# A change to a kernel

A Trainium2 kernel in Tile. Each change is traced through the code before it is run; then its result is given, and at the end why.

## The inputs

From the reference program:

~~~python
D_MODEL = 1024
BATCH = 1
SEQ = 1024
DEPTH = 1
DEC_BATCH = 1
DEC_SEQ = 32
PAST_LEN = 128
CHUNK = 64
MIX_WIDTH = D_MODEL
SB_WIDTH = MIX_WIDTH // 2
SB_HEADS = 8
SB_HEAD_DIM = SB_WIDTH // SB_HEADS
SB_BLOCK = 128
SB_SCALE = SB_HEAD_DIM ** -0.5
GLA_WIDTH = MIX_WIDTH - SB_WIDTH
GLA_HEADS = 4
GLA_KEY_WIDTH = GLA_WIDTH // 2
GLA_HEAD_K = GLA_KEY_WIDTH // GLA_HEADS
GLA_HEAD_V = GLA_WIDTH // GLA_HEADS
GLA_SCALE = GLA_HEAD_K ** -0.5
GATE_RANK = 16
GATE_TAU = 16.0
D_FF = ((8 * D_MODEL // 3 + 127) // 128) * 128
IN_WIDTH = 3 * SB_WIDTH + 2 * GLA_KEY_WIDTH + 2 * GLA_WIDTH + GATE_RANK
EPS = 1e-6
kernel_name = 'hymba_stickbreak_gla_macaron_stream_step'
_drawn_inputs = setup_inputs
def setup_inputs(seed: int = 0) -> dict:
    key = jax.random.key(seed)
    ks = jax.random.split(key, 32)
    def nrm(k, shape, scale):
        return jax.random.normal(k, shape, jnp.float32) * scale
    def gain(k, n):
        return 1.0 + nrm(k, (DEPTH, n), 0.05)
    return {
        'x_prompt': nrm(ks[0], (BATCH, SEQ, D_MODEL), 1.0),
        'x_sample': nrm(ks[1], (DEC_BATCH, DEC_SEQ, D_MODEL), 1.0),
        'cache_sb_k': nrm(ks[2], (DEPTH, DEC_BATCH, PAST_LEN, SB_HEADS, SB_HEAD_DIM), 1.0),
        'cache_sb_v': nrm(ks[3], (DEPTH, DEC_BATCH, PAST_LEN, SB_HEADS, SB_HEAD_DIM), 1.0),
        'state_gla': nrm(ks[4], (DEPTH, DEC_BATCH, GLA_HEADS, GLA_HEAD_K, GLA_HEAD_V), 0.5),
        'g_ffn1': gain(ks[5], D_MODEL),
        'w_ffn1_gate': nrm(ks[6], (DEPTH, D_MODEL, D_FF), D_MODEL ** -0.5),
        'w_ffn1_up': nrm(ks[7], (DEPTH, D_MODEL, D_FF), D_MODEL ** -0.5),
        'w_ffn1_down': nrm(ks[8], (DEPTH, D_FF, D_MODEL), D_FF ** -0.5),
        'g_mix': gain(ks[9], D_MODEL),
        'w_in': nrm(ks[10], (DEPTH, D_MODEL, IN_WIDTH), D_MODEL ** -0.5),
        'w_gate_up': nrm(ks[11], (DEPTH, GATE_RANK, GLA_KEY_WIDTH), GATE_RANK ** -0.5),
        'b_gate': nrm(ks[12], (DEPTH, GLA_KEY_WIDTH), 0.1),
        'g_q': gain(ks[13], SB_HEAD_DIM),
        'g_k': gain(ks[14], SB_HEAD_DIM),
        'g_sb_out': gain(ks[15], SB_HEAD_DIM),
        'g_gla_out': gain(ks[16], GLA_HEAD_V),
        'w_out': nrm(ks[17], (DEPTH, MIX_WIDTH, D_MODEL), MIX_WIDTH ** -0.5),
        'g_ffn2': gain(ks[18], D_MODEL),
        'w_ffn2_gate': nrm(ks[19], (DEPTH, D_MODEL, D_FF), D_MODEL ** -0.5),
        'w_ffn2_up': nrm(ks[20], (DEPTH, D_MODEL, D_FF), D_MODEL ** -0.5),
        'w_ffn2_down': nrm(ks[21], (DEPTH, D_FF, D_MODEL), D_FF ** -0.5),
        'g_final': gain(ks[22], D_MODEL),
    }
def setup_inputs(seed=0):
    import zlib
    import numpy as np
    out = dict(_drawn_inputs(seed))
    spreads = {}
    factors = {'g_q': 4.388, 'g_gla_out': 3.283, 'g_ffn2': 3.679}
    for name, (base, spread) in spreads.items():
        noise = np.random.default_rng([zlib.crc32(name.encode()), seed]).standard_normal(out[name].shape)
        drawn = base * np.exp(spread * noise) if base else spread * noise
        out[name] = __import__('jax').numpy.asarray(drawn.astype(out[name].dtype))
    for name, factor in factors.items():
        out[name] = (out[name] * factor).astype(out[name].dtype)
    return out
~~~

## The kernel

This version passes the check below. Parts that the changes do not touch are left out, as marked.

~~~python
from contextlib import ExitStack
import numpy as np
import concourse.bass as bass
import concourse.tile as tile
from concourse import mybir
F32 = mybir.dt.float32
F32R = mybir.dt.float32r
BF16 = mybir.dt.bfloat16
AF = mybir.ActivationFunctionType
ALU = mybir.AluOpType
PSUM = bass.MemoryType.PSUM
P = 128
D = 1024
KT = 8
FT = 22
SEQ = 1024
DEC = 32
PAST = 128
NB = SEQ // P
NR = SEQ + DEC
CW = 352
NCH = 3
EPS = 1e-6
def cs(c):
    return slice(c * CW, (c + 1) * CW)
class Ctx:
    pass
def load_split(S, src, hi_pool, tag, pool=False):
# ... lines 29 to 34 left out
def split_to(S, hi, lo, src, pool=False):
# ... lines 36 to 45 left out
def newton(S, t, y, v):
    nc = S.nc
    nc.vector.scalar_tensor_tensor(t, v, S.eps, t, op0=ALU.add, op1=ALU.mult)
    nc.vector.scalar_tensor_tensor(y, t, -3.0, y, op0=ALU.add, op1=ALU.mult)
def norm_stat(S, c, pe):
    nc = S.nc
    st = S.ps.tile([P, CW], F32, name="st", tag="acc")
    acc = None
    for d in range(KT):
        sq = S.tmp.tile([P, CW], F32, name="sq", tag="sqx", bufs=2)
# ... lines 56 to 64 left out
        nc.tensor.matmul(st, S.ones_d, acc, start=True, stop=True)
    y = S.tmp.tile([P, CW], F32, name="rs_y", tag="rsy", bufs=1)
    t = S.tmp.tile([P, CW], F32, name="rs_t", tag="rst", bufs=1)
    nc.scalar.activation(y, st, AF.Abs_reciprocal_sqrt, bias=S.eps)
# ... lines 69 to 71 left out
def norm_h(S, c, g, pe=False):
# ... lines 73 to 79 left out
def ffn(S, wg, wu, wd, after, first=None, norms={}):
# ... lines 81 to 105 left out
    def down_group(f0, n, last):
# ... lines 107 to 113 left out
        def one(d, c):
# ... lines 115 to 119 left out
            xs = S.x[d][:, cs(c)]
# ... lines 121 to 133 left out
    for gi, n in enumerate(GROUPS):
        for i in range(n):
            up_tile(f)
            f += 1
            if pend is not None:
# ... lines 139 to 142 left out
def run(items, filler=()):
    total, cost = sum(w for w, _ in items), sum(c for c, _ in filler)
    filler = list(filler)
    done = spent = n = 0
    for w, fn in items:
        fn()
        done += w
        while n < len(filler) and spent * total < cost * done:
            filler[n][1]()
            spent += filler[n][0]
            n += 1
    for _, fn in filler[n:]:
        fn()
def proj(S, src, cb):
    nc = S.nc
    hold = {}
    def one(c, k):
        def go():
            if "w" not in hold:
                hold["w"] = load_split(S, src, S.wp, "w", True)
            if k == 0:
                hold[c] = S.ps.tile([P, CW], F32, name="pj", tag="acc")
            mm3(nc, hold[c], hold["w"], slice(k * P, k * P + P), S.h[k], cs(c), k == 0, k == KT - 1)
            if k == KT - 1:
                cb(c, hold.pop(c))
        return 3, go
# ... lines 169 to 205 stand in the diff
        def go():
            ps = S.ptr.tile([P, 4, P], F32, name="tr", tag="tr")
            for b in range(4):
                nc.tensor.transpose(ps[:, b], src()[:, (b0 + b) * P : (b0 + b + 1) * P], S.ident)
            put(b0, P, ps)
        return 3, go
    def last():
        ps = S.ptr.tile([P, 4, P], F32, name="tr", tag="tr")
        nc.tensor.transpose(ps[:DEC, 0], src()[:, SEQ:NR], S.ident)
        put(NB, DEC, ps[:DEC, 0:1])
    return [four(0), four(4), (1, last)]
HS = [slice(0, 64), slice(64, 128)]
def gla_lowrank(S, A, G):
    nc = S.nc
    raw = S.tmp.tile([P, KT, 16], F32, name="lrw", bufs=1)
    nc.sync.dma_start(raw, A["wlr"])
    w = S.tmp.tile([P, KT, 32], F32R, name="lrw2", bufs=1)
    split_to(S, w[:, :, 0:16], w[:, :, 16:32], raw)
    G.lr = S.x[3][0:32]
    def one(c):
        def go():
            ps = S.ps.tile([P, CW], F32, name="plr", tag="acc")
            for k in range(KT):
                for a in range(2):
                    nc.tensor.matmul(ps[:32], w[:, k], S.h[k][:, a, cs(c)], start=(k == 0 and a == 0), stop=(k == KT - 1 and a == 1))
            nc.scalar.activation(G.lr[:, cs(c)], ps[:32], AF.Copy)
        return 16, go
    return [one(c) for c in range(NCH)]
def gla_qk(S, A, hp):
    nc = S.nc
    qg, kg = S.x[4 + 2 * hp], S.x[5 + 2 * hp]
    q = proj(S, A["win"][12 + hp], lambda c, ps: nc.scalar.activation(qg[:, cs(c)], ps, AF.Copy, scale=0.125))
    k = proj(S, A["win"][14 + hp], lambda c, ps: nc.vector.tensor_copy(kg[:, cs(c)], ps))
    return q, k
def gla_v(S, A, hp, vs):
    nc = S.nc
    def put(h):
        def cb(c, ps):
            if c == 0:
                vs.append(S.stage.tile([P, NR], F32, name="vs", tag="kf" if h == 0 else "vf"))
            nc.scalar.activation(vs[h][:, cs(c)], ps, AF.Copy)
        return cb
    return [proj(S, A["win"][16 + 2 * hp + h], put(h)) for h in range(2)]
def gla_items(S, A, G, hp, vs):
    nc = S.nc
    qg, kg = S.x[4 + 2 * hp], S.x[5 + 2 * hp]
    E = lambda name: G.e.tile([P, NR], F32, name=name, tag="E")
    items = []
    T = Ctx()
    T.X = {}
    def logits(c):
        def go():
            if c == 0:
                T.B = G.one.tile([P, NR], F32, name="B", tag="B")
                T.a = E("absl")
            ps = S.pst.tile([P, CW], F32, name="plg", tag="st")
            nc.tensor.matmul(ps, G.wgu[:, hp * P : hp * P + P], G.lr[:, cs(c)], start=True, stop=True)
            nc.scalar.activation(T.a[:, cs(c)], ps, AF.Abs, bias=G.bg[:, hp : hp + 1])
            nc.vector.tensor_scalar(T.B[:, cs(c)], ps, G.bg[:, hp : hp + 1], 0.0, op0=ALU.add, op1=ALU.min)
            if c == NCH - 1:
                nc.scalar.activation(T.a, T.a, AF.Exp, scale=-1.0)
                nc.scalar.activation(T.a, T.a, AF.Ln, bias=1.0)
                nc.vector.tensor_sub(T.B, T.B, T.a)
                nc.vector.tensor_tensor_scan(T.B, G.reset, T.B, 0.0, op0=ALU.mult, op1=ALU.add)
                T.M = {6: level_operand(6), 5: level_operand(5)}
        return go
    def clear():
        T.AT = [G.one.tile([P, NB + 1, P], F32, name=f"AT{h}", tag=f"AT{h}") for h in range(2)]
        for h in range(2):
            nc.gpsimd.memset(T.AT[h], 0.0)
    blk = lambda t, n, half: t[:, :n].rearrange("p (b two h) -> p b two h", two=2, h=half)
    def level_operand(lv):
        half = 1 << lv
        n = SEQ if lv >= 5 else NR
        M = E("M")
        b4, m4, q4, k4 = (blk(t, n, half) for t in (T.B, M, qg, kg))
        ref = b4[:, :, 0, half - 1 : half].broadcast_to([P, n // (2 * half), half])
        nc.vector.tensor_sub(m4[:, :, 1], b4[:, :, 1], ref)
        nc.vector.tensor_sub(m4[:, :, 0], ref, b4[:, :, 0])
        nc.scalar.activation(M[:, :n], M[:, :n], AF.Exp, scale=1.0 / 16)
        nc.vector.tensor_mul(m4[:, :, 0], m4[:, :, 0], k4[:, :, 0])
        nc.vector.tensor_mul(m4[:, :, 1], m4[:, :, 1], q4[:, :, 1])
        return M
# ... lines 289 to 318 stand in the diff
        mask = G.masks[:rows, mask, :w]
        if lv is not None:
# ... lines 321 to 335 stand in the diff
                elif lv == 3:
                    products(1)
                else:
                    products(0)
                    carry()
        return go
    def products(lv):
        pr = E("pr")
        n = NR
        if lv is None:
            nc.vector.tensor_mul(pr, qg, kg)
        elif lv == 1:
            m4 = blk(T.M[1], NR, 2)
            for i in range(2):
                o = pr[:, i * NR // 2 : (i + 1) * NR // 2].rearrange("p (b t) -> p b t", t=2)
                nc.vector.tensor_mul(o, m4[:, :, 1], m4[:, :, 0, i : i + 1].broadcast_to([P, NR // 4, 2]))
        else:
            n = NR // 2
            b4, q4, k4 = (blk(t, NR, 1) for t in (T.B, qg, kg))
            o = pr[:, :n].unsqueeze(2)
            nc.vector.tensor_sub(o, b4[:, :, 1], b4[:, :, 0])
            nc.scalar.activation(pr[:, :n], pr[:, :n], AF.Exp, scale=1.0 / 16)
            nc.vector.tensor_mul(o, o, q4[:, :, 1])
            nc.vector.tensor_mul(o, o, k4[:, :, 0])
        T.X[lv] = []
        for h in range(2):
            x = G.e.tile([P, NR], F32R, name="X", tag="E")
            split_to(S, x[HS[h], :n], x[HS[1 - h], :n], pr[HS[h], :n])
            T.X[lv].append(x)
    def sums(lv, h, c0, n, b0, nb, mask):
        def go():
            ps = S.pz.tile([P, 512], F32, name="sm", tag="z")
            nc.tensor.matmul(ps[:, :n], G.ones, T.X[lv][h][:, c0 : c0 + n], start=True, stop=True)
            rows = P if b0 < NB else DEC
            src = ps[:rows, :n].rearrange("p (b t) -> p b t", b=nb)
            if lv is not None:
                src = src.rearrange("p b (g t) -> p b g t", t=1 << lv)
            put(h, b0, nb, lv, mask, src)
# ... lines 374 to 380 left out
    def carry():
        qe, kb = E("qe"), E("kb")
        T.qe, T.kb = qe, kb
        for n0, n1, w in ((0, SEQ, P), (SEQ, NR, DEC)):
            bv = T.B[:, n0:n1].rearrange("p (b t) -> p b t", t=w)
            nc.vector.tensor_sub(kb[:, n0:n1].rearrange("p (b t) -> p b t", t=w), bv[:, :, w - 1 : w].broadcast_to([P, (n1 - n0) // w, w]), bv)
        nc.scalar.activation(kb, kb, AF.Exp, scale=1.0 / 16)
        nc.vector.tensor_mul(kb, kb, kg)
        nc.scalar.activation(qe, T.B, AF.Exp, scale=1.0 / 16)
        nc.vector.tensor_mul(qe, qe, qg)
        T.dec = G.one.tile([P, NB + 1], F32, name="dec", tag="dec")
        nc.scalar.activation(T.dec[:, :NB].unsqueeze(2), T.B[:, :SEQ].rearrange("p (b t) -> p b t", t=P)[:, :, P - 1 : P], AF.Exp, scale=1.0 / 16)
        nc.scalar.activation(T.dec[:, NB : NB + 1], T.B[:, NR - 1 : NR], AF.Exp, scale=1.0 / 16)
        T.kr = G.one.tile([P, NB + 1, P], F32, name="kr", tag="kr")
        T.st = [None] * (NB + 1)
        T.s0 = G.st.tile([P, P], F32, name="s0", tag="S")
        nc.sync.dma_start(T.s0, A["state"][hp])
    T.vr = None
    def put_v(h):
        def put(b0, rows, ps):
            if T.vr is None:
                T.vr = G.one.tile([P, NB + 1, 2, P], F32, name="vr", tag="vr")
            nc.scalar.activation(T.vr[:rows, b0 : b0 + ps.shape[1], h], ps, AF.Copy)
        return put
    def state(b):
        def go():
            rows = P if b < NB else DEC
            ps = S.pav.tile([P, 2, P], F32, name="ps_s", tag="av")
            nc.tensor.matmul(ps, T.kr[:rows, b], T.vr[:rows, b], start=True, stop=True)
            new = G.st.tile([P, P], F32, name="Sn", tag="S")
            for h in range(2):
                if b == 0:
                    nc.vector.tensor_copy(new[HS[h]], ps[HS[h], h])
                else:
                    old = T.st[b - 1] if b < NB else T.s0
                    nc.vector.scalar_tensor_tensor(new[HS[h]], old[HS[h]], T.dec[HS[h], b : b + 1], ps[HS[h], h], op0=ALU.mult, op1=ALU.add)
            T.st[b] = new
# ... lines 418 to 436 stand in the diff
    items += [(0, lambda: products(None))] + [(1, logits(c)) for c in range(NCH)] + [(0, clear)]
    vt = [rows_of(S, lambda h=h: vs[h], put_v(h)) for h in range(2)]
    early = hp == 1
# ... lines 440 to 454 stand in the diff
    T = Ctx()
    q = T.q = S.x[p]
    T.k = T.v = None
# ... lines 458 to 502 stand in the diff
    return T, fill
def sb_operands(S, A, T, p):
    nc = S.nc
    q, k, v = T.q, T.k, T.v
    T.qh, T.ql, T.ks = ([S.att.tile([P, NR], F32R, name=n, tag=n) for _ in range(2)] for n in ("qh", "ql", "ks"))
    if p > 0:
        split_to(S, T.qh[1], T.ql[1], q)
        for t in (T.qh, T.ql):
            for h in range(2):
                nc.sync.dma_start(t[0][HS[h]].bitcast(F32), t[1][HS[0]].bitcast(F32))
            nc.sync.dma_start(t[1][HS[0]].bitcast(F32), t[1][HS[1]].bitcast(F32))
        a, b = T.ks
        nc.scalar.activation(a, k, AF.Copy)
        nc.sync.dma_start(b[HS[0]].bitcast(F32), a[HS[1]].bitcast(F32))
        nc.vector.tensor_sub(b[HS[1]], k[HS[1]], a[HS[1]].bitcast(F32))
        nc.vector.tensor_sub(a[HS[1]], k[HS[0]], a[HS[0]].bitcast(F32))
    else:
        for h in range(2):
            a, b = HS[h], HS[1 - h]
# ... lines 522 to 526 left out
    T.vs = None
    def put(dst, src):
        d4 = dst.rearrange("p b (f d) -> p b f d", d=64)
        split_to(S, d4[:, :, 0::3], d4[:, :, 1:3], src.rearrange("p b (h d) -> p b h d", d=64))
    def put_rows(b0, rows, ps):
        if T.vs is None:
            T.vs = S.att.tile([P, NB + 1, 2 * P], F32R, name="vs", tag="vs", bufs=1)
        put(T.vs[:rows, b0 : b0 + ps.shape[1]], ps)
    T.kc = S.att.tile([P, 2, PAST], F32R, name="kc", tag="kc", bufs=1)
    T.vc = S.att.tile([P, 1, 2 * P], F32R, name="vc", tag="vc", bufs=1)
    ck = S.tmp.tile([P, PAST], F32, name="ck", tag="ck", bufs=1)
    nc.sync.dma_start(ck, A["ck"][p])
    for h in range(2):
        split_to(S, T.kc[HS[h], h], T.kc[HS[1 - h], h], ck[HS[h]])
    cv = S.tmp.tile([P, P], F32, name="cv", tag="cv", bufs=1)
    nc.sync.dma_start(cv, A["cv"][p])
    put(T.vc, cv.unsqueeze(1))
    return rows_of(S, lambda: v, put_rows)
def av_sum(S, out, av, h):
    nc = S.nc
    a, b = slice(64 * h, 64 * h + 64), slice(64 - 64 * h, 128 - 64 * h)
    n = av.shape[-1]
    t = S.tmp.tile([P, 256], F32, name="avt", tag="avt")
    nc.scalar.activation(t[a, :n], av[b], AF.Copy)
    nc.vector.tensor_add(out, t[a, :n], av[a])
class Block:
    def __init__(self, S, T, p, h, i):
        self.S, self.T, self.p, self.h, self.i = S, T, p, h, i
    def scores(self):
        S, T, h, i = self.S, self.T, self.h, self.i
        nc = S.nc
        L = (i + 1) * P
        qs = slice(i * P, L)
        f = S.big.tile([P, NR], F32, name="f", tag="f")
        w = S.big.tile([P, NR], F32, name="w", tag="b")
        nc.gpsimd.memset(f[:, L : L + 1], 1.0)
        n = L if L <= 512 else L // 2
        for s0 in range(0, L, n):
            z = S.pz.tile([P, 512], F32, name="z", tag="z")
            last = s0 + n == L
            nc.tensor.matmul(z[:, :n], T.qh[h][:, qs], T.ks[h][:, s0 : s0 + n], start=True, stop=False)
# ... lines 568 to 575 stand in the diff
        self.w = w
    def turn(self, k0):
        S, T, i = self.S, self.T, self.i
        j = i // 2
        if i % 2 == 0 and k0 == 0:
            T.wt[self.h, j] = [S.wt.tile([P, 4, 2, 256], F32R, name="wt", tag="wt") for _ in range((2 * j + 5) // 4)]
        n4 = min(4, i + 1 - k0)
        ps = S.ptr.tile([P, 4, P], F32, name="tr", tag="tr")
        for b in range(n4):
            S.nc.tensor.transpose(ps[:, b], self.w[:, (k0 + b) * P : (k0 + b + 1) * P], S.ident)
# ... lines 586 to 588 left out
    def values(self):
        S, T, h, j = self.S, self.T, self.h, self.i // 2
        wt = T.wt.pop((h, j))
        av = S.pav.tile([P, 256], F32, name="av", tag="av")
        nk = 2 * j + 2
        for kb in range(nk):
            o = P if kb == nk - 1 else 0
            for a in range(2):
                S.nc.tensor.matmul(av[:, o:], T.vs[:, kb, h * P : h * P + P], wt[kb // 4][:, kb % 4, a, o:], start=kb == 0 and a == 0, stop=kb == nk - 1 and a == 1)
        av_sum(S, S.x[self.p][HS[h], j * 256 : j * 256 + 256], av, h)
class Sample:
    W = PAST + DEC
    def __init__(self, S, T, p):
        self.S, self.T, self.p = S, T, p
    def scores(self):
        S, T, W = self.S, self.T, self.W
        nc = S.nc
        z = S.pz.tile([P, 512], F32, name="zs", tag="z")
        f = S.tmp.tile([DEC, 2, W + 1], F32, name="fs", tag="fs", bufs=1)
        w = self.w = S.tmp.tile([DEC, 2, W], F32, name="ws", tag="ws", bufs=1)
        nc.gpsimd.memset(f[:, :, W : W + 1], 1.0)
        zv = z[:DEC, : 2 * W].rearrange("p (h s) -> p h s", h=2)
        for h in range(2):
            qh, ql, kn = T.qh[h][:, SEQ:NR], T.ql[h][:, SEQ:NR], T.ks[h][:, SEQ:NR]
            nc.tensor.matmul(zv[:, h, :PAST], qh, T.kc[:, h], start=True, stop=False)
            nc.tensor.matmul(zv[:, h, :PAST], ql, T.kc[:, h], start=False, stop=True)
            nc.tensor.matmul(zv[:, h, PAST:], qh, kn, start=True, stop=False)
# ... lines 616 to 624 stand in the diff
    def turn(self):
        S, w = self.S, self.w
        nc = S.nc
        ps = S.ptr.tile([P, 4, P], F32, name="tr", tag="tr")
        for h in range(2):
            nc.tensor.transpose(ps[:, 0, h * DEC : h * DEC + DEC], w[:, h, :PAST], S.ident[:DEC, :DEC])
            nc.tensor.transpose(ps[:DEC, 1, h * DEC : h * DEC + DEC], w[:, h, PAST:], S.ident[:DEC, :DEC])
        self.wc = S.tmp.tile([P, 2, 2 * DEC], F32R, name="wc", tag="wc", bufs=1)
        self.wn = S.tmp.tile([DEC, 2, 2 * DEC], F32R, name="wn", tag="wn", bufs=1)
        split_to(S, self.wc[:, 0], self.wc[:, 1], ps[:, 0, : 2 * DEC])
        split_to(S, self.wn[:, 0], self.wn[:, 1], ps[:DEC, 1, : 2 * DEC])
    def values(self):
        S, T = self.S, self.T
        nc = S.nc
        av = S.pav.tile([P, 256], F32, name="avs", tag="av")
        for h in range(2):
            o = av[:, h * DEC : h * DEC + DEC]
            hc, hw = slice(h * P, h * P + P), slice(h * DEC, h * DEC + DEC)
            for a in range(2):
                nc.tensor.matmul(o, T.vc[:, 0, hc], self.wc[:, a, hw], start=a == 0, stop=False)
            for a in range(2):
                nc.tensor.matmul(o, T.vs[:DEC, NB, hc], self.wn[:, a, hw], start=False, stop=a == 1)
            av_sum(S, S.x[self.p][HS[h], SEQ:NR], o, h)
def sb_items(S, A, T, p, vt):
    T.wt = {}
    blocks = [Block(S, T, p, h, i) for h in range(2) for i in range(NB)]
    sm = Sample(S, T, p)
    items = [(1, blocks[0].scores)] + vt[:1] + [(1, blocks[1].scores)] + vt[1:]
# ... lines 653 to 672 left out
def out_group(S, parts, d, c):
    nc = S.nc
    ps = S.ps.tile([P, CW], F32, name="po", tag="acc")
    n = 4 * len(parts)
    for m in range(n):
        slabs, k0 = parts[m // 4]
        o = (m % 4) * 256 + (d % 2) * P
        mm3(nc, ps, slabs(d // 2), slice(o, o + P), S.h[k0 + m % 4], cs(c), m == 0, m == n - 1)
    xs = S.x[d][:, cs(c)]
    nc.vector.tensor_add(xs, xs, ps)
def body(tc, A):
    nc = tc.nc
    S = Ctx()
    S.nc = nc
    S.tc = tc
    def opener(es):
        return lambda name, bufs=1, **k: es.enter_context(tc.tile_pool(name=name, bufs=bufs, reuse_waits="tile", **k))
    xs = A["xs"]
    with ExitStack() as top:
        pool = opener(top)
        const = pool("const")
        S.eps = const.tile([P, 1], F32, name="eps")
        nc.vector.memset(S.eps, EPS)
        first = const.tile([P, 1], F32, name="first")
        nc.scalar.activation(first, S.eps, AF.Abs_reciprocal_sqrt)
        S.ones_d = const.tile([P, P], F32, name="ones_d")
        nc.vector.memset(S.ones_d, 1.0 / D)
        gains = const.tile([P, 4, KT], F32, name="gains")
        consts = const.tile([P, 3, P], F32, name="consts")
        S.ident, S.ones64 = consts[:, 0], consts[:, 1]
        S.identb = const.tile([P, P], BF16, name="identb")
        S.maskb = const.tile([P, P], BF16, name="maskb")
# ... lines 705 to 710 stand in the diff
            S.x.append(xp.tile([P, NR], F32, name=f"x{d}"))
            nc.sync.dma_start(S.x[d][:, cs(0)], A["x"][d][:, cs(0)])
        nc.sync.dma_start(gains, A["gains"])
        nc.vector.tensor_scalar_mul(gains, gains, -0.5)
        hp = pool("hp")
        S.h = [hp.tile([P, 2, NR], F32R, name=f"h{d}") for d in range(KT)]
        S.raw = pool("raw", 2)
        S.wp = pool("wp", 2)
        def ffn_pools(es):
# ... lines 720 to 722 left out
            S.tmp = pool("tmp", 2)
            S.ps = pool("psf", 8, space=PSUM)
        with ExitStack() as es:
            ffn_pools(es)
            for c in range(NCH):
                for d in range(KT if c else 0):
                    nc.sync.dma_start(S.x[d][:, cs(c)], A["x"][d][:, cs(c)])
                norm_h(S, c, gains[:, 0], c > 0)
                if c == 0:
# ... lines 732 to 738 stand in the diff
                norm_h(S, c, gains[:, 1], False)
                for d in (4, 5, 3, 6, 7, 0, 1, 2):
                    nc.sync.dma_start(xs[d][:, cs(c)], S.x[d][:, cs(c)])
            G = Ctx()
            lr = gla_lowrank(S, A, G)
            ffn(S, A["w1g"], A["w1u"], A["w1d"], mix_norm, first)
            q0, k0 = gla_qk(S, A, 0)
            run(q0[0])
            mix_norm(NCH - 1)
            run(k0[0] + lr[0:1] + q0[1] + k0[1] + lr[1:2] + q0[2] + k0[2] + lr[2:3])
        with ExitStack() as es:
            pool = opener(es)
            S.stage = pool("stage", side="right")
            S.tmp = pool("tmp2", 2, side="right")
            S.ps = pool("psa", 2, space=PSUM)
            S.pz = pool("psz", 2, space=PSUM)
            S.ptr = pool("pst", 2, space=PSUM)
            S.pav = pool("psv", 1, space=PSUM)
            S.pst = pool("psn", 1, space=PSUM)
            with ExitStack() as eg:
                pool = opener(eg)
                G.e, G.small, G.one, G.st = pool("ge", 5), pool("gs"), pool("g1"), pool("gst", NB + 2)
                S.big = pool("gbig", 1)
                S.nbuf = None
                G.reset = G.small.tile([P, NR], F32, name="reset")
# ... lines 764 to 768 left out
                G.bg = G.small.tile([P, 2], F32, name="bg")
                nc.sync.dma_start(G.bg, A["bg"])
                G.ones = G.small.tile([P, P], F32R, name="ones")
                nc.scalar.activation(G.ones, S.ones128, AF.Copy, scale=float(P))
                vs0, vs1 = [], []
# ... lines 774 to 783 stand in the diff
                        t = S.tmp.tile([P, CW], F32, name="rs", tag="sq")
                        o = S.x[4 + h][:, cs(c)]
                        if h < 2:
                            o = S.tmp.tile([P, CW], F32, name="oc", tag="oc", bufs=1)
                            nc.sync.dma_start(o, A["os"][h][:, cs(c)])
                        nc.scalar.activation(t, ps, AF.Sigmoid)
# ... lines 790 to 793 left out
                    return flat(proj(S, A["win"][20 + h], cb))
            with ExitStack() as eg:
                pool = opener(eg)
                S.att, S.big, S.wt = pool("att", 2), pool("big", 2), pool("wt", 3)
                fills = [gate(2), gate(0), gate(1) + gate(3)]
# ... lines 799 to 811 stand in the diff
                        fill = fill + fills[p]
                    else:
                        for c in range(NCH):
                            for k in (6, 7, 4, 5):
                                hi, lo = S.h[k][:, 0, cs(c)], S.h[k][:, 1, cs(c)]
                                o = S.x[k][:, cs(c)]
                                if k < 6:
                                    o = lo.bitcast(F32)
                                    nc.sync.dma_start(o, A["os"][k - 4][:, cs(c)])
# ... lines 821 to 828 stand in the diff
                        def ready(k):
                            split_to(S, S.h[k][:, 0], S.h[k][:, 1], S.x[k], True)
                            nc.sync.dma_start(S.x[k], xs[k])
                        fill = [(12, lambda d=d, c=c: out_group(S, [(slab_a, 4)], d, c)) for ds in ((6, 7), (4, 5), (0, 1, 2)) for c in range(NCH) for d in ds]
# ... lines 833 to 846 stand in the diff
                run(prev)
                split_to(S, S.h[3][:, 0], S.h[3][:, 1], S.x[3], True)
                nc.sync.dma_start(S.x[3], xs[3])
        with ExitStack() as es:
            ffn_pools(es)
            slabs_b = [load_split(S, A["wo"][4 + j], S.wd, "wd") for j in range(4)]
            for c in range(NCH):
                for d in range(KT):
                    out_group(S, ([(slab_a, 4)] if d == 3 else []) + [(lambda j: slabs_b[j], 0)], d, c)
                    if c and d == 1:
                        norm_h(S, c - 1, gains[:, 2])
            def final(c):
                r = norm_stat(S, c, False)
                for d in range(KT):
                    t = S.x[d][:, cs(c)]
                    nc.scalar.activation(t, t, AF.Copy, scale=gains[:, 3, d : d + 1])
# ... lines 863 to 866 left out
            ffn(S, A["w2g"], A["w2u"], A["w2d"], final, norms={0: lambda: norm_h(S, NCH - 1, gains[:, 2])})
            final(NCH - 1)
def constants():
    i = np.arange(P)
    ident = np.eye(P, dtype=np.float32)
    ones64 = np.where(i[:, None] // 64 == i[None, :] // 64, 1.0 / 64, 0.0)
    causal = np.where(i[None, :] >= i[:, None], -1e30, 0.0)
    consts = np.stack([ident, ones64, causal], 1).astype(np.float32)
    reset = np.ones((P, NR), np.float32)
    reset[:, ::P] = 0.0
    s, t = i[:, None], i[None, :]
    masks = [(s >> (lv + 1) == t >> (lv + 1)) & ((s >> lv) % 2 == 0) & ((t >> lv) % 2 == 1) for lv in range(5)]
# ... lines 879 to 881 left out
def layouts(i):
    c = np.ascontiguousarray
    rows = lambda p, s: np.concatenate([p.reshape(SEQ, -1), s.reshape(DEC, -1)], 0)
# ... lines 885 to 905 left out
    two = lambda v: np.concatenate([v[0], v[0]])
# ... lines 907 to 913 left out
def kernel(**inputs):
# ... lines 915 to 918 left out
    A = {n: nc.dram_tensor(n, a.shape, mybir.dt.from_np(a.dtype), kind="ExternalInput").ap() for n, a in arrays.items()}
    for n, s in _OUTS.items():
        A[n] = nc.dram_tensor(n + "_out", s, F32, kind="ExternalOutput").ap()
    A["xs"] = nc.dram_tensor("x_spill", (KT, P, NR), F32, kind="Internal").ap()
    A["os"] = nc.dram_tensor("o_spill", (2, P, NR), F32, kind="Internal").ap()
# ... lines 924 to 940 left out
~~~

## The check

Each version is built for the chip and then run in the instruction-level simulator with its race detector on. The run must end, and the outputs must be finite and agree with the reference within bounds. A version can fail by a data race, a semaphore race, a deadlock, NaN or inf, wrong values, a read of memory that it has not written, or a refusal by the build. The simulator fills memory that was never written with NaN and refuses most reads of bytes that still belong to an earlier tile. Tile gives a tile its slot at its first write; tiles of one tag take their slots in the order in which the code first writes them, while other ready work may be reordered; a deadlock over slots is found when the kernel is built. The race detector takes semaphore waits and drains, with what follows from them, as order. Queue order serves between TensorE's matmuls and transposes, except in the row-tile case below; on another engine it does not order a compute instruction's write after an earlier compute instruction's read, whatever the distance. It also counts as data races, when nothing orders them, two engines on one PSUM bank and 32-partition quadrant, reads included; two matmuls from different row tiles of one tiling mode into one bank and quadrant; and two Pool instructions in which different Q7 cores both read or both write the same 16 partitions, the cores being counted from each operand's start partition. A wait on an engine's compute instruction covers its earlier compute instructions. Most reads of SBUF or PSUM bytes last written under another tensor's name are refused, padding included.

## Change 1, to the kernel above

~~~diff
--- before.py
+++ after.py
@@ -169,37 +169,49 @@
     return [[one(c, k) for k in range(KT)] for c in range(NCH)]
 def flat(lists):
     return [x for y in lists for x in y]
+def rsqrt(S, st, groups):
+    nc = S.nc
+    n = groups * (NB + 1)
+    v = S.tmp.tile([P, n], F32, name="nv", tag="nv")
+    nc.gpsimd.memset(v, 1.0)
+    nc.vector.tensor_scalar_add(v[:, : n - groups], st[:, : n - groups], EPS)
+    nc.vector.tensor_scalar_add(v[:DEC, n - groups :], st[:DEC, n - groups : n], EPS)
+    r = S.tmp.tile([P, NB + 1, groups], F32, name="nr", tag="nr", bufs=4)
+    nc.gpsimd.tensor_tensor(r.rearrange("p b g -> p (b g)"), v, S.mhalf[:, :n], op=ALU.pow)
+    return r
+def means(S, sq, ones, groups):
+    nc = S.nc
+    st = S.pst.tile([P, CW], F32, name="st", tag="st")
+    for b in range(NB + 1):
+        n = P if b < NB else DEC
+        nc.tensor.matmul(st[:n, groups * b : groups * b + groups], sq[:, b * P : b * P + n], ones[:, :: P // groups], start=True, stop=True)
+    return rsqrt(S, st, groups)
 class Norm:
-    def __init__(self, S, t, ones, g, tag="f"):
-        self.tag, self.also = tag, None
-        self.S, self.t, self.ones, self.g, self.v = S, t, ones, g, None
-    def stat(self, c):
-        def go():
-            S, nc, t = self.S, self.S.nc, self.t
-            if self.v is None:
-                self.v = S.nbuf[0] if S.nbuf else S.big.tile([P, NR], F32, name="nv", tag=self.tag)
-            sq = S.tmp.tile([P, CW], F32, name="sq", tag="sq")
-            nc.scalar.activation(sq, t[:, cs(c)], AF.Square)
-            st = S.pst.tile([P, CW], F32, name="st", tag="st")
-            nc.tensor.matmul(st, self.ones, sq, start=True, stop=True)
-            nc.vector.tensor_copy(self.v[:, cs(c)], st)
-            if c == NCH - 1:
-                self.finish()
-        return 4, go
-    def finish(self):
-        S, nc, t, v = self.S, self.S.nc, self.t, self.v
-        y = S.nbuf[1] if S.nbuf else S.big.tile([P, NR], F32, name="ny", tag="b")
-        nc.scalar.activation(y, v, AF.Abs_reciprocal_sqrt, bias=S.eps)
-        if self.also:
-            self.also()
-        for c in range(NCH):
-            r = S.tmp.tile([P, CW], F32, name="nt", tag="sq")
-            yc = y[:, cs(c)]
-            nc.gpsimd.tensor_mul(r, yc, yc)
-            newton(S, r, yc, v[:, cs(c)])
-            nc.vector.scalar_tensor_tensor(t[:, cs(c)], t[:, cs(c)], self.g, yc, op0=ALU.mult, op1=ALU.mult)
-    def stats(self):
-        return [self.stat(c) for c in range(NCH)]
+    def __init__(self, S, t, ones, groups, g, tag="f"):
+        self.S, self.t, self.ones, self.groups, self.g, self.tag = S, t, ones, groups, g, tag
+    def stat(self):
+        S = self.S
+        sq = square_buf(S, self.tag)
+        S.nc.scalar.activation(sq, self.t, AF.Square)
+        self.r = means(S, sq, self.ones, self.groups)
+    def apply(self):
+        S, nc, t = self.S, self.S.nc, self.t
+        for b0, nb in ((0, 4), (4, 4), (NB, 1)):
+            ps = S.ptr.tile([P, 4, P], F32, name="tr", tag="tr")
+            rows = P if b0 < NB else DEC
+            for b in range(nb):
+                r = self.r[:rows, b0 + b].unsqueeze(2).broadcast_to([rows, self.groups, P // self.groups])
+                nc.tensor.transpose(ps[:, b, :rows], r, S.ident[:rows, :rows])
+            w = nb * P if b0 < NB else DEC
+            tb = t[:, b0 * P : b0 * P + w]
+            nc.vector.scalar_tensor_tensor(tb, tb, self.g, ps.rearrange("p b t -> p (b t)")[:, :w], op0=ALU.mult, op1=ALU.mult)
+    def parts(self):
+        return [(4, self.stat), (4, self.apply)]
+def square_buf(S, tag):
+    if S.nbuf:
+        S.nbuf.append(S.nbuf.pop(0))
+        return S.nbuf[-1]
+    return S.big.tile([P, NR], F32, name="sqb", tag=tag)
 def rows_of(S, src, put):
     nc = S.nc
     def four(b0):
@@ -289,30 +301,28 @@
     def ahead(lv):
         if lv >= 0:
             T.M[lv] = level_operand(lv)
-    def level6(h):
-        def go():
-            M, AT = T.M[6], T.AT[h]
-            ps = S.pz.tile([P, 512], F32, name="g6", tag="z")
-            for b in range(NB):
-                o = b * P
-                nc.tensor.matmul(ps[:64, b * 64 : b * 64 + 64], M[HS[h], o : o + 64], M[HS[h], o + 64 : o + P], start=True, stop=True)
-            nc.scalar.activation(AT[0:64, 0:NB, 64:P], ps[:64].rearrange("p (b t) -> p b t", b=NB), AF.Copy)
-            if h == 1:
-                ahead(4)
-        return go
-    def level5(h):
-        def go():
-            M, AT = T.M[5], T.AT[h]
-            ps = S.pz.tile([P, 512], F32, name="g5", tag="z")
-            for b in range(2 * NB):
-                o = b * 64
-                nc.tensor.matmul(ps[:32, b * 32 : b * 32 + 32], M[HS[h], o : o + 32], M[HS[h], o + 32 : o + 64], start=True, stop=True)
-            p4 = ps[:32].rearrange("p (b two t) -> p b two t", two=2, t=32)
-            nc.scalar.activation(AT[0:32, 0:NB, 32:64], p4[:, :, 0], AF.Copy)
-            nc.scalar.activation(AT[64:96, 0:NB, 96:P], p4[:, :, 1], AF.Copy)
-            if h == 1:
-                ahead(3)
-        return go
+    def pair(name):
+        return [S.pz.tile([P, 512], F32, name=name, tag="z") for _ in range(2)]
+    def level6():
+        M, ps = T.M[6], pair("g6")
+        for b in range(NB):
+            o = b * P
+            for h in range(2):
+                nc.tensor.matmul(ps[h][:64, b * 64 : b * 64 + 64], M[HS[h], o : o + 64], M[HS[h], o + 64 : o + P], start=True, stop=True)
+        for h in range(2):
+            nc.scalar.activation(T.AT[h][0:64, 0:NB, 64:P], ps[h][:64].rearrange("p (b t) -> p b t", b=NB), AF.Copy)
+        ahead(4)
+    def level5():
+        M, ps = T.M[5], pair("g5")
+        for b in range(2 * NB):
+            o = b * 64
+            for h in range(2):
+                nc.tensor.matmul(ps[h][:32, b * 32 : b * 32 + 32], M[HS[h], o : o + 32], M[HS[h], o + 32 : o + 64], start=True, stop=True)
+        for h in range(2):
+            p4 = ps[h][:32].rearrange("p (b two t) -> p b two t", two=2, t=32)
+            nc.scalar.activation(T.AT[h][0:32, 0:NB, 32:64], p4[:, :, 0], AF.Copy)
+            nc.scalar.activation(T.AT[h][64:96, 0:NB, 96:P], p4[:, :, 1], AF.Copy)
+        ahead(3)
     def put(h, b0, n, lv, mask, src):
         out = T.AT[h][:, b0 : b0 + n] if b0 < NB else T.AT[h][:DEC, NB : NB + 1, :DEC]
         rows, _, w = out.shape
@@ -321,15 +331,18 @@
             out = out.rearrange("p b (g two t) -> p b g two t", two=2, t=1 << lv)[:, :, :, 1]
             mask = mask.rearrange("p (g two t) -> p g two t", two=2, t=1 << lv)[:, :, 1]
         nc.vector.copy_predicated(out, mask.unsqueeze(1).broadcast_to(list(out.shape)), src)
-    def gram(lv, h, b0, n):
+    def gram(lv, b0, n):
         def go():
-            ps = S.pz.tile([P, 4, P], F32, name="gr", tag="z")
+            pss = pair("gr")
             w = P if b0 < NB else DEC
             for b in range(b0, b0 + n):
-                m = T.M[lv][HS[h], b * P : b * P + w]
-                nc.tensor.matmul(ps[:w, b - b0, :w], m, m, start=True, stop=True)
-            put(h, b0, n, lv, 1 + lv, ps[:w, :n, :w].rearrange("p b (g two t) -> p b g two t", two=2, t=1 << lv)[:, :, :, 1])
-            if h == 1 and b0 == 8:
+                for h in range(2):
+                    m = T.M[lv][HS[h], b * P : b * P + w]
+                    nc.tensor.matmul(pss[h][:w, (b - b0) * P : (b - b0) * P + w], m, m, start=True, stop=True)
+            for h in range(2):
+                ps = pss[h].rearrange("p (b t) -> p b t", t=P)
+                put(h, b0, n, lv, 1 + lv, ps[:w, :n, :w].rearrange("p b (g two t) -> p b g two t", two=2, t=1 << lv)[:, :, :, 1])
+            if b0 == 8:
                 if lv == 4:
                     ahead(2)
                     ahead(1)
@@ -418,19 +431,20 @@
             if b >= NB - 1:
                 nc.sync.dma_start(A["sp" if b < NB else "ss"][hp], new)
         return go
-    def outp(h, b0, n):
+    def outp(b0, n):
         def go():
-            o = S.x[4 + 2 * hp + h]
-            ps = S.pz.tile([P, 512], F32, name="go", tag="z")
+            pss = pair("go")
             for b in range(b0, b0 + n):
                 rows = P if b < NB else DEC
-                out = ps[:, (b - b0) * P : (b - b0) * P + rows]
-                nc.tensor.matmul(out, T.vr[:rows, b, h], T.AT[h][:rows, b, :rows], start=True, stop=b == 0)
-                if b > 0:
-                    s = T.st[b - 1] if b < NB else T.s0
-                    nc.tensor.matmul(out, s[HS[h]], T.qe[HS[h], b * P : b * P + rows], start=False, stop=True)
+                outs = [pss[h][:, (b - b0) * P : (b - b0) * P + rows] for h in range(2)]
+                for h in range(2):
+                    nc.tensor.matmul(outs[h], T.vr[:rows, b, h], T.AT[h][:rows, b, :rows], start=True, stop=b == 0)
+                s = None if b == 0 else T.st[b - 1] if b < NB else T.s0
+                for h in range(2 if b else 0):
+                    nc.tensor.matmul(outs[h], s[HS[h]], T.qe[HS[h], b * P : b * P + rows], start=False, stop=True)
             w = n * P if b0 < NB else DEC
-            nc.scalar.activation(o[:, b0 * P : b0 * P + w], ps[:, :w], AF.Copy)
+            for h in range(2):
+                nc.scalar.activation(S.x[4 + 2 * hp + h][:, b0 * P : b0 * P + w], pss[h][:, :w], AF.Copy)
         return go
     parts = ((0, 4), (4, 4), (8, 1))
     diag = last_levels(None)
@@ -440,15 +454,15 @@
     if early:
         items += vt[0] + vt[1]
     items += diag
-    items += [(4, level6(h)) for h in range(2)] + [(4, level5(h)) for h in range(2)]
+    items += [(6, level6), (6, level5)]
     for lv in range(4, 1, -1):
-        items += [(n, gram(lv, h, b0, n)) for h in range(2) for b0, n in parts]
+        items += [(2 * n, gram(lv, b0, n)) for b0, n in parts]
     items += last_levels(1) + last_levels(0)
     if not early:
         items += vt[0] + vt[1]
     items += rows_of(S, lambda: T.kb, lambda b0, rows, ps: nc.vector.tensor_copy(T.kr[:rows, b0 : b0 + ps.shape[1]], ps))
     items += [(2, state(b)) for b in range(NB + 1)]
-    items += [(2 * n, outp(h, b0, n)) for h in range(2) for b0, n in parts]
+    items += [(4 * n, outp(b0, n)) for b0, n in parts]
     return items
 def sb_project(S, A, p):
     nc = S.nc
@@ -458,45 +472,27 @@
     def put_k(c, ps):
         if c == 0:
             T.k = S.stage.tile([P, NR], F32, name="kf", tag="kf")
-            T.nk = Norm(S, T.k, S.ones64, S.vec[:, 1:2])
-        nc.vector.tensor_copy(T.k[:, cs(c)], ps)
+            T.nk = Norm(S, T.k, S.ones64, 2, S.vec[:, 1:2])
+        nc.scalar.activation(T.k[:, cs(c)], ps, AF.Copy)
     def put_v(c, ps):
         if c == 0:
             T.v = S.stage.tile([P, NR], F32, name="vf", tag="vf")
-        nc.vector.tensor_copy(T.v[:, cs(c)], ps)
+        nc.scalar.activation(T.v[:, cs(c)], ps, AF.Copy)
         if c == NCH - 1:
             nc.sync.dma_start(A["v"][p], T.v)
     def put_q(c, ps):
         if c == 0:
-            T.sq = S.big.tile([P, NR], F32, name="sq", tag="f")
+            T.sq = square_buf(S, "f")
         nc.scalar.activation(T.sq[:, cs(c)], ps, AF.Square)
-        nc.vector.tensor_scalar(q[:, cs(c)], ps, S.vec[:, 0:1], -2.0, op0=ALU.mult, op1=ALU.mult)
+        nc.vector.tensor_scalar(q[:, cs(c)], ps, S.vec[:, 0:1], 0.125, op0=ALU.mult, op1=ALU.mult)
     def scales():
-        st = S.pst.tile([P, CW], F32, name="st", tag="st")
-        for b in range(NB + 1):
-            n = P if b < NB else DEC
-            nc.tensor.matmul(st[:n, 2 * b : 2 * b + 2], T.sq[:, b * P : b * P + n], S.ones64[:, 0::64], start=True, stop=True)
-        n = 2 * NB + 2
-        T.qv = v = S.tmp.tile([P, n], F32, name="qv", tag="qv", bufs=1)
-        nc.vector.tensor_copy(v[:, : n - 2], st[:, : n - 2])
-        nc.vector.memset(v[:, n - 2 :], 1.0)
-        nc.vector.tensor_copy(v[:DEC, n - 2 :], st[:DEC, n - 2 : n])
-        T.nk.also = inverse
-    def inverse():
-        n, v = 2 * NB + 2, T.qv
-        y = S.tmp.tile([P, n], F32, name="qy", tag="qy", bufs=1)
-        t = S.tmp.tile([P, n], F32, name="qt", tag="qt", bufs=1)
-        nc.scalar.activation(y, v, AF.Abs_reciprocal_sqrt, bias=S.eps)
-        nc.vector.tensor_mul(t, y, y)
-        newton(S, t, y, v)
-        T.rq = S.tmp.tile([P, 2, n], F32, name="rq", tag="rq")
-        nc.vector.tensor_scalar_mul(T.rq[:, 0], y, 0.0625)
-        nc.vector.tensor_scalar_mul(T.rq[:, 1], y, -0.0625)
+        T.rq = means(S, T.sq, S.ones64, 2)
+        T.rn = S.tmp.tile([P, NB + 1, 2], F32, name="rn", tag="rn")
+        nc.gpsimd.tensor_scalar_mul(T.rn, T.rq, -1.0)
     pq = proj(S, A["win"][p], put_q)
     pk = proj(S, A["win"][4 + p], put_k)
     pv = proj(S, A["win"][8 + p], put_v)
-    st = lambda c: [(4, lambda: T.nk.stat(c)[1]())]
-    fill = flat(pq) + pk[0] + [(2, scales)] + st(0) + pk[1] + st(1) + pk[2] + pv[0][:4] + st(2) + pv[0][4:] + pv[1] + pv[2]
+    fill = flat(pq) + pk[0][:4] + [(2, scales)] + pk[0][4:] + pk[1] + pk[2] + pv[0] + [(4, lambda: T.nk.stat())] + pv[1] + [(4, lambda: T.nk.apply())] + pv[2]
     def done():
         nc.sync.dma_start(A["k"][p], T.k)
     fill.append((0, done))
@@ -568,8 +564,8 @@
             nc.tensor.matmul(z[:, :n], T.ql[h][:, qs], T.ks[h][:, s0 : s0 + n], start=False, stop=not last)
             if last:
                 nc.tensor.matmul(z[:, n - P : n], S.identb, S.maskb, start=False, stop=True)
-            nc.scalar.activation(f[:, s0 : s0 + n], z[:, :n], AF.Sigmoid, scale=T.rq[:, 0, 2 * i + h : 2 * i + h + 1])
-            nc.scalar.activation(w[:, s0 : s0 + n], z[:, :n], AF.Sigmoid, scale=T.rq[:, 1, 2 * i + h : 2 * i + h + 1])
+            nc.scalar.activation(f[:, s0 : s0 + n], z[:, :n], AF.Sigmoid, scale=T.rn[:, i, h : h + 1])
+            nc.scalar.activation(w[:, s0 : s0 + n], z[:, :n], AF.Sigmoid, scale=T.rq[:, i, h : h + 1])
         fr = f[:, 0:L][:, ::-1]
         nc.vector.tensor_tensor_scan(fr, fr, fr, 1.0, op0=ALU.mult, op1=ALU.bypass)
         nc.vector.tensor_mul(w[:, :L], w[:, :L], f[:, 1 : L + 1])
@@ -616,9 +612,8 @@
             nc.tensor.matmul(zv[:, h, PAST:], ql, kn, start=False, stop=False)
             nc.tensor.matmul(zv[:, h, PAST:], S.identb[:DEC, :DEC], S.maskb[:DEC, :DEC], start=False, stop=True)
         for h in range(2):
-            r = T.rq[:DEC, :, 2 * NB + h : 2 * NB + h + 1]
-            nc.scalar.activation(f[:, h, :W], zv[:, h], AF.Sigmoid, scale=r[:, 0])
-            nc.scalar.activation(w[:, h], zv[:, h], AF.Sigmoid, scale=r[:, 1])
+            nc.scalar.activation(f[:, h, :W], zv[:, h], AF.Sigmoid, scale=T.rn[:DEC, NB, h : h + 1])
+            nc.scalar.activation(w[:, h], zv[:, h], AF.Sigmoid, scale=T.rq[:DEC, NB, h : h + 1])
             fr = f[:, h, 0:W][:, ::-1]
             nc.vector.tensor_tensor_scan(fr, fr, fr, 1.0, op0=ALU.mult, op1=ALU.bypass)
         nc.vector.tensor_mul(w, w, f[:, :, 1 : W + 1])
@@ -705,6 +700,8 @@
         S.ones128 = const.tile([P, P], F32, name="ones128")
         nc.vector.memset(S.ones128, 1.0 / P)
         S.vec = const.tile([P, 4], F32, name="vec")
+        S.mhalf = const.tile([P, 2 * NB + 2], F32, name="mhalf")
+        nc.gpsimd.memset(S.mhalf, -0.5)
         xp = pool("xp")
         S.x = []
         for d in range(KT):
@@ -732,7 +729,6 @@
                     first = [load_split(S, w[0], S.wp, "w", True) for w in (A["w1g"], A["w1u"])]
             nc.sync.dma_start(consts, A["consts"])
             nc.sync.dma_start(S.vec, A["vec"])
-            nc.vector.tensor_scalar_mul(S.vec, S.vec, -0.5)
             nc.vector.tensor_copy(S.identb, consts[:, 0])
             nc.vector.tensor_copy(S.maskb, consts[:, 2])
             def mix_norm(c):
@@ -774,10 +770,11 @@
                 v0, v1 = gla_v(S, A, 0, vs0), gla_v(S, A, 1, vs1)
                 q1, k1 = gla_qk(S, A, 1)
                 run(gla_items(S, A, G, 0, vs0), flat(v0[0] + v0[1] + q1 + k1 + v1[0] + v1[1]))
-                norms = [Norm(S, S.x[4 + h], S.ones128, S.vec[:, 3:4], "n") for h in range(4)]
+                norms = [Norm(S, S.x[4 + h], S.ones128, 1, S.vec[:, 3:4], "n") for h in range(4)]
                 T, fill = sb_project(S, A, 0)
                 gi = gla_items(S, A, G, 1, vs1)
-                gi[5:5] = norms[0].stats() + norms[1].stats()
+                gi[5:5] = [(4, norms[0].stat), (4, norms[1].stat)]
+                gi[8:8] = [(4, norms[0].apply), (4, norms[1].apply)]
                 run(gi, fill)
                 def gate(h):
                     def cb(c, ps):
@@ -799,13 +796,13 @@
                 vt = sb_operands(S, A, T, 0)
                 for d in (4, 5):
                     nc.sync.dma_start(A["os"][d - 4], S.x[d])
-                S.nbuf = S.x[4:6]
+                S.nbuf = [S.x[4], S.x[5]]
                 slabs = {}
                 def slab_a(j):
                     if j not in slabs:
                         slabs[j] = load_split(S, A["wo"][j], S.wp, "w", True)
                     return slabs[j]
-                prev = norms[2].stats()
+                prev = norms[2].parts()
                 for p in range(4):
                     if p < 3:
                         Tn, fill = sb_project(S, A, p + 1)
@@ -821,8 +818,8 @@
                                 split_to(S, hi, lo, o, False)
                         for k in (6, 7):
                             nc.sync.dma_start(S.x[k], xs[k])
-                        run(prev)
-                        prev = []
+                        run(prev[:1])
+                        prev = prev[1:]
                         S.nbuf = None
                         for k in (4, 5):
                             nc.sync.dma_start(S.x[k], xs[k])
@@ -833,14 +830,14 @@
                     items = sb_items(S, A, T, p, vt)
                     items[6:6] = prev[:1]
                     items[9:9] = prev[1:2]
-                    items[12:12] = prev[2:3]
                     if p == 1:
-                        items[15:15] = norms[3].stats()
+                        items[12:12] = [(4, norms[3].stat)]
+                        items[15:15] = [(4, norms[3].apply)]
                     if p == 3:
                         for k in range(3):
                             items.insert(12 + 5 * k, (0, lambda k=k: ready(k)))
                     run(items, fill)
-                    prev = Norm(S, S.x[p], S.ones64, S.vec[:, 2:3]).stats()
+                    prev = Norm(S, S.x[p], S.ones64, 2, S.vec[:, 2:3]).parts()
                     if p < 3:
                         T = Tn
                         vt = sb_operands(S, A, T, p + 1)
~~~

### Trace

1. Hunks in order.
 - `rsqrt`/`means`/`Norm`/`square_buf`: new tags `nv` (2 buffers) and `nr` (4), PSUM `st`, `tr`; Newton replaced by a Pool `pow`.
 - `level6`, `level5`, `gram`, `outp`: both heads together, two tiles of tag `z` each.
 - Item weights changed.
 - `sb_project`: K and V evacuated by ScalarE, q scaled by 0.125, new `rn`.
 - `Block.scores`, `Sample.scores`: scales from `rn` and `rq`.
 - `body`: `S.mhalf` added, scaling of `S.vec` removed, norm insertions moved, `S.nbuf` rotated.

2. Signs and factors. `newton` gives t=(v+eps)y², then y=(t-3)y, about -2r. The old scales were 0.0625·(-2r) = -0.125r for `f` and +0.125r for `w`. The old q was ps·(-0.5g)·(-2) = g·ps. The new q is 0.125·g·ps, with `T.rn` = -r for `f` and `T.rq` = r for `w`. The products are equal. A mask of -1e30 times r still drives `w` to 0 and `f` to 1. In the norms, (-0.5g)(-2r) became g·r. `gains` keeps its -0.5 and still goes with `newton`. The factors agree.

3. `means`. For b=0, `sq[:, 0:128]` is stationary and `ones[:, ::64]` gives columns 0 and 64, so the output is `st[:128, 0:2]`. At b=4 it is columns 8:10. At b=8, n=32 gives `st[:32, 16:18]`. With groups=1 the step is 128, one column, ending at `st[:32, 8:9]`. Each matmul clears the bank's bits but not its data, as the Trainium skill's PSUM page states, and no column accumulates. This closes.

4. Unwritten bytes in `rsqrt`? n=18: memset fills all of `v`; the first add reads `st[:, :16]`, written on 128 partitions; the second reads `st[:32, 16:18]`. Rows 32 to 127 of the last block stay 1.0. `S.mhalf` has 18 columns, all written, and n is 18 or 9. Pool touches only SBUF here, PSUM being read by VectorE, as the skill's engine table requires. Every Pool operand starts at partition 0, so each core stays on its own partitions. Whether Pool takes `ALU.pow` the Trainium skill does not say; no printed line contradicts it.

5. `apply`. `r[:rows, b]` is `[128,2]`, broadcast to `[128,2,64]`; its transpose puts r[token, ch//64] at channel ch. For b0=0, four transposes fill `ps[:, 0:4]` and w=512. For b0=4, columns 512 to 1023 of t. For b0=8, `ps[:, 0, :32]` is written and exactly 32 columns are read. The multiply has one PSUM tensor input, so VectorE reads it properly. The stationary operand takes partitions from dim 0 and has a zero step inside the row; `ident[:32,:32]` matches K=32. Legal by the printed rules. Each tile `tr` is released by its VectorE read, so two slots suffice.

6. Row tiles in the paired code. `ps[0]` receives rows 0-63 and `ps[1]` rows 64-127. Do they share a bank? Each is `[P, 512]` fp32, 2048 bytes, one whole bank, and both are live, hence different banks. `pz` has 2 slots and each pair's reads come before the next pair's first write in program order. First writes are h=0 then h=1, as created. `sums` takes and releases one tile per item, and fillers run only between items. No slot cycle follows.

7. `outp` at b=1: K=128 into `outs[0]`, K=128 into `outs[1]`, then K=64 accumulates into each. A start in one bank does not clear the other. Next b's start clears bits only after b's own group has ended. b=0 skips the second loop. b=8 uses K=32 then K=64, different tiling modes, with `s0` as state. `gst` has 10 slots for `s0` and 9 states. `gram` at b0=8 writes `[:32, 0:32]` and reads `ps[:32, :1, :32]`; at b0=4 the offsets run 0 to 384. These close.

8. `nr` lifetimes. Phase GLA 1: `rq0`, two norms and the k norm, at most 4. p=0: `rq0`, norm 2, `rq1`, k norm: 4. p=1: `rq1`, `rq2`, k norm, and either x0's norm or norm 3; x0's apply is at index 9 and norm 3's stat at 12, so 4. p=2: 4. p=3: fewer. `rn` has 2 buffers for p and p+1. No fifth live tile appears.

9. `stage` slots under changed weights. In the first GLA run `vs1` first writes `kf` at filler entry 104 of 144, about 71.5% of the items' weight. The reads of `vs0` end before the last 61 or 68 weight units (7+18+36, plus 7). The unseen `last_levels` weights would have to bring the total above about 238 for a cycle; the printed part sums to 144. In the second run `T.k` first writes at about 95 of 226, after the early `vt`. No cycle is shown.

10. Rotation of `S.nbuf`. `T.sq` is held from `put_q(0)` to `scales`, whereas each `stat` uses its buffer at once. Can two calls of `square_buf` fall between? p=0: only norm 2's stat. p=2: only x1's stat. p=1 has x0's stat at index 6 and norm 3's at 12. If `T.sq` is taken before index 6, the call at 12 returns that same buffer and overwrites its c=0 part.

11. Numbers for p=1. Filler cost is 226+72=298. `put_q(0)` needs spent=21, so more than 7.05% of the weight; `scales` needs about 28%. Items 0-4 weigh 9, and item 5 is left out, as is the total. With 16 blocks having scores, up to 8 key-block transposes and up to 8 value blocks each, a total well over 142 is likely, which puts `put_q(0)` after index 6. Then only norm 3's stat lies in the window and gets the other buffer. The printed lines do not establish a clobber; this is the main open risk.

12. Last parts. At p=3, `run(prev[:1])` uses `nbuf` before `S.nbuf = None` and before x4, x5 are reloaded; the remaining apply lands at index 6, before `ready(2)`. `norms[0]` and `norms[1]` apply to x4, x5 before the copies to `os`. The final `run(prev)` takes a `big` tile of tag `f`. Space: `mhalf` adds 72 bytes and `nr`, `nv` a few hundred, while the GLA phase loses the 4224-byte `ny` tile that tag `b` held.

13. Weighing. No fault is established. The riskiest new access is the Square into the rotated buffer during p=1; two buffers and only one intervening call before `scales` close it if the unseen weights are as estimated. The broadcast transpose and Pool `pow` come next. The forecast is a pass.

Verdict before the run: it passes the check (chance of passing: 75 in 100).

### Result

The version was refused by the build.

~~~text
AssertionError: matmul: the stationary operand (lhsT) lowers to [[9, 128], [1, 1], [0, 128]], which must be a [K, M] pattern with exactly one free dimension (got 3 dims including the partition dim); slice or rearrange lhsT so its free dims merge (the compiler back end: "RHS AP can only have one free dimension")
  line 922, in kernel: body(tc, A)
  line 778, in body: run(gi, fill)
  line 148, in run: fn()
  line 204, in apply: nc.tensor.transpose(ps[:, b, :rows], r, S.ident[:rows, :rows])
~~~

## Trying a fix

The message says that a stationary operand must be a [K, M] pattern with one free dimension, and that this one lowers to [[9, 128], [1, 1], [0, 128]]. In `apply`, `r` is `self.r[:rows, b0 + b]` broadcast to `[rows, groups, P // groups]`. With groups=1 the row is 9 elements, the group dimension [1, 1], the repeat [0, 128]: two free dimensions. With groups=2 they would be [1, 2] and [0, 64], which no single step can merge. Step 5 checked the values and called the form legal. The line passing `r` to `nc.tensor.transpose` set the refusal off. A repair has to supply 128 contiguous columns per block, for both group counts. Writing the broadcast into an SBUF tile first does so, and tag `sq`, otherwise left to `gate`, already has room.

~~~diff
--- before.py
+++ after.py
@@ -202,5 +202,7 @@
             for b in range(nb):
                 r = self.r[:rows, b0 + b].unsqueeze(2).broadcast_to([rows, self.groups, P // self.groups])
-                nc.tensor.transpose(ps[:, b, :rows], r, S.ident[:rows, :rows])
+                e = S.tmp.tile([P, P], F32, name="re", tag="sq")
+                nc.vector.tensor_copy(e[:rows].rearrange("p (g t) -> p g t", g=self.groups), r)
+                nc.tensor.transpose(ps[:, b, :rows], e[:rows], S.ident[:rows, :rows])
             w = nb * P if b0 < NB else DEC
             tb = t[:, b0 * P : b0 * P + w]
~~~

`e[:rows]` lowers to one free dimension of step 1, and VectorE takes the zero-step broadcast as an input, as `level_operand` already does. Each 512-byte tile fits the two 1408-byte slots that `gate` needs under tag `sq`, so no space is added, and its transpose releases it. The last block copies and reads 32 rows only. What remains is faults that the refusal hid: the rotation of `S.nbuf` at p=1, and slots in the second phase. A pass is likelier than not. Chance of passing: 77 in 100.

The patched version gave wrong values.

~~~text
output 0 (1, 1024, 1024): relative error 8.453e-02 (under 2e-2 is asked for); farthest at (0, 418, 63): -0.3255913555622101 for 0.6023106575012207
output 1 (1, 32, 1024): relative error 2.629e-06 (under 2e-2 is asked for); farthest at (0, 25, 823): -1.3425647020339966 for -1.342551589012146
output 2 (1, 1, 1024, 8, 64): relative error 4.225e-07 (under 2e-2 is asked for); farthest at (0, 0, 297, 6, 22): 2.168172836303711 for 2.168175458908081
output 3 (1, 1, 1024, 8, 64): relative error 4.180e-07 (under 2e-2 is asked for); farthest at (0, 0, 557, 0, 57): -1.8082904815673828 for -1.8082932233810425
output 4 (1, 1, 4, 64, 128): relative error 2.515e-06 (under 2e-2 is asked for); farthest at (0, 0, 3, 13, 24): 4.753523826599121 for 4.753582954406738
[cut]
~~~

### A second try, on top of the first

The first fault is gone: the version builds and runs. Outputs 1 to 4 agree, and only output 0 is wrong, farthest at token 418, in columns 352 to 703 of c=1. The lines printed before the cut report nothing else. The fault it hid is likely the risk of steps 10 and 11. At p=1 `put_q(0)` takes one of the two `S.nbuf` buffers; x0's stat at index 6 rotates to the other; norm 3's stat at 12 returns the first and squares x7 over it. Between `put_q(1)` and `put_q(2)` this spoils tokens 0 to 703 and spares the sample, as observed; the left-out weights decide it. The rotation in `square_buf` set it off. A repair must reserve the buffer until `scales`, whatever the weights, so `T.sq` gets its own.

~~~diff
--- before.py
+++ after.py
@@ -210,8 +210,7 @@
     def parts(self):
         return [(4, self.stat), (4, self.apply)]
-def square_buf(S, tag):
+def square_buf(S, tag, k=0):
     if S.nbuf:
-        S.nbuf.append(S.nbuf.pop(0))
-        return S.nbuf[-1]
+        return S.nbuf[k]
     return S.big.tile([P, NR], F32, name="sqb", tag=tag)
 def rows_of(S, src, put):
@@ -485,5 +484,5 @@
     def put_q(c, ps):
         if c == 0:
-            T.sq = square_buf(S, "f")
+            T.sq = square_buf(S, "f", 1)
         nc.scalar.activation(T.sq[:, cs(c)], ps, AF.Square)
         nc.vector.tensor_scalar(q[:, cs(c)], ps, S.vec[:, 0:1], 0.125, op0=ALU.mult, op1=ALU.mult)
~~~

While `S.nbuf` is set, `T.sq` now always lies in x5 and every `stat` in x4, so no stat can overwrite a part of `T.sq` before `scales`. Each stat reads its squares within its own item, and a later write of x4 waits for those reads under Tile. No tile, slot or byte is added. Outside `S.nbuf` nothing changes. The main risk is that output 0 has another cause in the paired GLA levels, which read as equivalent. Chance of passing: 87 in 100.

The patched version passed the check.

The pass confirms both patches together; the patched version was not run on a chip. They cure both faults for the check. Given up are the alternation of stats between x4 and x5, so consecutive stats share x4, and one extra copy per block. "A repair has to supply 128 contiguous columns" is too strong: the message asks for one free dimension. Where `put_q(0)`, `put_q(1)` and `put_q(2)` fall rests on left-out weights. The wrong token 418 beside a right sample fits the order given, while the pass shows only that sharing the buffer was the fault.

## Why change 1 failed

The rule for the first fault is the builder's, quoted in its message: a stationary operand has its partition dimension and exactly one free dimension. Before the change `Norm` multiplied by `yc`, a plain slice, and transposed no broadcast view.

The second fault has a rule of its own. Tile orders the accesses to a tile as the code writes them, but does not know that two uses of one tile mean different values. A buffer handed out by hand must stay out of circulation until its last reader. `T.sq` is filled in three parts and read only in `scales`, so a rotation over two buffers is safe only with at most one other call in between. Before the change `T.sq` was a pool tile of tag `f` with its own slot, and `S.nbuf` served only the norms.

On a chip. The build refuses this version, so no program exists and nothing reaches a chip.

The trace in hindsight. Step 5 went wrong. It said "The stationary operand takes partitions from dim 0 and has a zero step inside the row; `ident[:32,:32]` matches K=32. Legal by the printed rules." It tested partitions and K but never counted free dimensions. Step 13 listed "The broadcast transpose" as a risk without writing out its pattern.

Steps 10 and 11 found the second mechanism, then set it aside on an estimate. Step 11 took "a total well over 142" to put `put_q(0)` after index 6, but 142 fits a weight of 1 for item 5, which is left out; each further unit of that weight raises the bound by about 14. Its conclusion that only norm 3's stat lies in the window, which step 13 repeats, was false. The wrong output 0, and the pass once `T.sq` had its own buffer, bear out the clobber. Reserving the buffer needs no estimate of weights.

To carry over. When a change feeds a broadcast or rearranged view to a matmul or transpose, write out its [step, count] list and confirm that the stationary operand is the partition dimension plus exactly one free dimension; a size-1 dimension beside a zero-step one counted as a second here. When buffers rotate by hand, reserve one that is filled over several items until its last read, rather than trusting an estimate of the schedule.
